# A change to a kernel

A Trainium2 kernel in Tile for eight cores. Each change is traced through the code before it is run; then its result is given, and at the end why.

## The inputs

From the reference program:

~~~python
D_MODEL = 1024
BATCH = 1
SEQ = 512
DEPTH = 1
ATT_PATTERNS = ((128, 1), (512, 4), (2048, 16))
ATT_GROUPS = len(ATT_PATTERNS)
ATT_HEADS = 8
ATT_HEAD_DIM = 64
ATT_WIDTH = ATT_HEADS * ATT_HEAD_DIM
ATT_BLOCK = 128
RWKV_WIDTH = D_MODEL
RWKV_HEAD_DIM = 64
RWKV_HEADS = RWKV_WIDTH // RWKV_HEAD_DIM
DECAY_LORA = 64
AAA_LORA = 64
GATE_LORA = 160
D_FF = 2816
CONV_WIDTH = 3
N_BRANCHES = 2
ATT_IN = ATT_GROUPS * 3 * ATT_WIDTH
RWKV_IN = 3 * RWKV_WIDTH + DECAY_LORA + AAA_LORA + GATE_LORA
GATE_IN = N_BRANCHES * D_MODEL
N_IN = ATT_IN + RWKV_IN + GATE_IN
RMS_EPS = 1e-6
GN_EPS = 64e-5
kernel_name = 'hybrid_dilated_attn_rwkv7_convffn_adaln'
_drawn_inputs = setup_float32
def setup_float32(seed: int = 0) -> dict:
    key = jax.random.key(0)
    ks = iter(jax.random.split(key, 32))
    f32 = jnp.float32
    L, D, C = DEPTH, D_MODEL, RWKV_WIDTH
    def nrm(shape, scale):
        return jax.random.normal(next(ks), shape, f32) * scale
    ramp = (jnp.arange(C, dtype=f32) / (C - 1)) ** 0.85
    inputs = {}
    inputs['x'] = nrm((BATCH, SEQ, D), 1.0)
    inputs['c'] = nrm((BATCH, D), 1.0)
    inputs['w_ada'] = nrm((L, D, 6 * D), 0.3 * D ** -0.5)
    inputs['b_ada'] = nrm((L, 6 * D), 0.02)
    inputs['norm1_w'] = 1.0 + nrm((L, D), 0.05)
    inputs['w_in'] = nrm((L, D, N_IN), D ** -0.5)
    inputs['b_gate'] = nrm((L, GATE_IN), 0.1)
    inputs['mu_shift'] = jax.random.uniform(next(ks), (L, RWKV_IN), f32)
    inputs['w0'] = -6.5 + 5.0 * ramp + nrm((L, C), 0.1)
    inputs['w2'] = nrm((L, DECAY_LORA, C), 0.1 * DECAY_LORA ** -0.5)
    inputs['a0'] = nrm((L, C), 0.1)
    inputs['a2'] = nrm((L, AAA_LORA, C), AAA_LORA ** -0.5)
    inputs['g2'] = nrm((L, GATE_LORA, C), GATE_LORA ** -0.5)
    inputs['k_k'] = 0.85 + nrm((L, C), 0.05)
    inputs['k_a'] = 1.0 + nrm((L, C), 0.05)
    inputs['r_k'] = nrm((L, RWKV_HEADS, RWKV_HEAD_DIM), 0.1)
    inputs['lnx_w'] = 1.0 + nrm((L, C), 0.05)
    inputs['lnx_b'] = nrm((L, C), 0.02)
    inputs['w_att_out'] = nrm((L, ATT_WIDTH, D), ATT_WIDTH ** -0.5)
    inputs['w_rwkv_out'] = nrm((L, C, D), C ** -0.5)
    inputs['w_o'] = nrm((L, D, D), D ** -0.5)
    inputs['norm2_w'] = 1.0 + nrm((L, D), 0.05)
    inputs['w_up'] = nrm((L, D, 2 * D_FF), D ** -0.5)
    inputs['conv_w'] = nrm((L, CONV_WIDTH, 2 * D_FF), CONV_WIDTH ** -0.5)
    inputs['conv_b'] = nrm((L, 2 * D_FF), 0.02)
    inputs['w_down'] = nrm((L, D_FF, D), D_FF ** -0.5)
    inputs['norm_f_w'] = 1.0 + nrm((D,), 0.05)
    return inputs
def setup_float32(seed=0):
    import zlib
    import numpy as np
    out = dict(_drawn_inputs(seed))
    spreads = {}
    factors = {'b_ada': 3.007,
     'norm1_w': 5.862,
     'b_gate': 8.0,
     'w2': 64.0,
     'a0': 8.0,
     'k_k': 200.0,
     'k_a': 7.638,
     'lnx_w': 200.0,
     'lnx_b': 200.0,
     'norm2_w': 29.544,
     'conv_b': 64.0,
     'w0': 6.216}
    for name, (base, spread) in spreads.items():
        noise = np.random.default_rng([zlib.crc32(name.encode()), seed]).standard_normal(out[name].shape)
        drawn = base * np.exp(spread * noise) if base else spread * noise
        out[name] = __import__('jax').numpy.asarray(drawn.astype(out[name].dtype))
    for name, factor in factors.items():
        out[name] = (out[name] * factor).astype(out[name].dtype)
    return out
def setup_inputs():
    return {k: jnp.asarray(v).astype(jnp.bfloat16) for k, v in setup_float32(0).items()}
~~~

## The kernel

This version passes the check below. Parts that the changes do not touch are left out, as marked.

~~~python
import concourse.bass as bass
from concourse import mybir
BF = mybir.dt.bfloat16
F32 = mybir.dt.float32
AF = mybir.ActivationFunctionType
ALU = mybir.AluOpType
AX = mybir.AxisListType
PSUM = bass.MemoryType.PSUM
GROUPS = [list(range(8))]
ALL = ("core_a", "core_b", "hbm")
ATT_IN = 4608
LOW = ATT_IN + 3072
GATE = LOW + 288
NEG = -1.0e9
def input_shard_spec():
    s = {n: (None, ALL) for n in ("w0", "a0", "k_k", "k_a", "lnx_w", "lnx_b", "b_gate")}
    s["r_k"] = (None, ALL, None)
    s["w2"] = (None, None, ALL)
    s["a2"] = (None, None, ALL)
    s["g2"] = (None, None, ALL)
    s["w_down"] = (None, ALL, None)
    return s
def kernel(tc, ins, outs):
    nc = tc.nc
    pid = nc.partition_id()
    out = outs[0]
    V, S, P, T = nc.vector, nc.scalar, nc.gpsimd, nc.tensor
    mm = T.matmul
    def after(b, a):
        tc.add_manual_dep(b.ins, a.ins.name, mybir.DependencyInfo(mybir.DependencyClass.NoSync, mybir.DependencyReason.DATA), reason="engine order")
    def bc(ap, axis, n):
        a = ap.unsqueeze(axis)
        shp = list(a.shape)
        shp[axis] = n
        return a.to_broadcast(shp)
    with tc.sbuf_pool(name="sb", bufs=1) as sb, tc.tile_pool(name="wk", bufs=2) as wk, \
            tc.tile_pool(name="psa", bufs=4, space=PSUM) as psa, \
            tc.tile_pool(name="psr", bufs=4, space=PSUM) as psr:
        def pA():
            return psa.tile([128, 512], F32, name="pa", tag="pa")
        def pR():
            return psr.tile([128, 512], F32, name="pr", tag="pr")
        w_in = ins["w_in"]
        ident = sb.tile([128, 128], BF, name="ident")
        P.memset(ident[:], 0.0)
        P.affine_select(out=ident[:], in_=ident[:], compare_op=ALU.not_equal, fill=1.0, base=0, pattern=[[-1, 128]], channel_multiplier=1)
        mhalf = sb.tile([128, 4], F32, name="mhalf")
        P.memset(mhalf[:], -0.5)
        pw_ = psa.tile([128, 512], F32, name="pa", tag="pa")
        rowc = sb.tile([8, 128], BF, name="rowc")
        nc.sync.dma_start(out=rowc[:], in_=ins["c"][0].rearrange("(t p) -> t p", p=128))
        wad1 = sb.tile([128, 8, 256], BF, name="wad1", tag="wad1")
        nc.sync.dma_start(out=wad1[:], in_=ins["w_ada"][0, :, bass.ds(pid * 256, 256)].rearrange("(k p) c -> p k c", p=128))
        xt = sb.tile([128, 4, 1024], BF, name="xt", tag="xt")
# ... lines 55 to 57 left out
        rowA = sb.tile([64, 128], BF, name="rowA")
# ... lines 59 to 61 left out
        rowB = sb.tile([10, 128], BF, name="rowB")
        rowD = sb.tile([5, 128], BF, name="rowD")
# ... lines 64 to 67 left out
        def wtile(name, n):
            return sb.tile([128, 8, n], BF, name=name, tag=name)
        def wload(t, col, n, dyn):
            off = (pid * dyn + col) if dyn else col
            return nc.sync.dma_start(out=t[:], in_=w_in[0, :, bass.ds(off, n)].rearrange("(k p) c -> p k c", p=128))
        wlo = wtile("wlo", 288)
        wk_ = wtile("wkk", 128)
        wr_ = wtile("wrr", 128)
        wv_ = wtile("wvv", 128)
        wload(wlo, LOW, 288, 0)
        nc.sync.dma_start(out=rowB[4:7, :], in_=mu_s[0:3072].rearrange("(t q) -> t q", t=3)[:, bass.ds(pid * 128, 128)])
        nc.sync.dma_start(out=rowB[7:9, :], in_=mu_s[3072:3328].rearrange("(t p) -> t p", p=128))
        nc.sync.dma_start(out=rowB[9:10, 0:32], in_=mu_s[3328:3360].rearrange("(t p) -> t p", p=32))
        w2a2 = sb.tile([128, 128], BF, name="w2a2")
        g2 = sb.tile([128, 2, 128], BF, name="g2")
        wat = sb.tile([128, 8, 9, 64], BF, name="wat", tag="wat")
        wg_ = wtile("wgt", 256)
        wad2 = sb.tile([128, 8, 512], BF, name="wad2", tag="wad2")
        xo = sb.tile([64, 1024], BF, name="xo")
        wao = sb.tile([64, 8, 1024], BF, name="wao", tag="wao")
        wro = sb.tile([128, 8, 1024], BF, name="wro")
        def late_loads():
            i_wk = wload(wk_, ATT_IN + 1024, 128, 128)
            def ld(**k):
                after(nc.sync.dma_start(**k), i_wk)
            ld(out=w2a2[0:64, :], in_=ins["w2"][0])
            ld(out=w2a2[64:128, :], in_=ins["a2"][0])
            after(wload(wr_, ATT_IN, 128, 128), i_wk)
            after(wload(wv_, ATT_IN + 2048, 128, 128), i_wk)
            for gs in (0, 1, 3, 4, 6, 7, 2, 5, 8):
                ld(out=wat[:, :, gs, :], in_=w_in[0, :, bass.ds(pid * 64 + gs * 512, 64)].rearrange("(k p) c -> p k c", p=128))
            ld(out=g2[:, 0, :], in_=ins["g2"][0, 0:128, :])
            ld(out=g2[0:32, 1, :], in_=ins["g2"][0, 128:160, :])
            after(wload(wg_, GATE, 256, 256), i_wk)
            ld(out=wad2[:], in_=ins["w_ada"][0, :, bass.ds(pid * 512 + 2048, 512)].rearrange("(k p) c -> p k c", p=128))
            ld(out=xo[:], in_=ins["x"][0, bass.ds(pid * 64, 64), :])
            ld(out=wao[:], in_=ins["w_att_out"][0].rearrange("(k p) c -> p k c", p=64))
            for q in range(4):
                i_wro = nc.sync.dma_start(out=wro[:, 2 * q:2 * q + 2, :], in_=ins["w_rwkv_out"][0, 256 * q:256 * q + 256, :].rearrange("(k p) c -> p k c", p=128))
                after(i_wro, i_wk)
            return i_wro
        dmy = sb.tile([128, 1], F32, name="dmy")
        V.memset(dmy[:], 0.0)
        S.activation(dmy[:], dmy[:], AF.Tanh)
        ptc = psr.tile([128, 8], BF, name="pr", tag="pr")
        i_ptc = T.transpose(ptc[:], rowc[:], ident[0:8, 0:8])
        for i in range(24):
            i_warm = mm(pw_[:, 0:128], ident[:], ident[:], start=True, stop=True)
            after(i_warm, i_ptc)
        crow = sb.tile([128, 8], BF, name="crow")
        i_crow = V.tensor_copy(crow[:], ptc[:])
        pins = {}
        def ada(wt, n, nm, stream=None, gate=None):
            ps = pR()
            for t in range(n):
                for k in range(8):
                    i = mm(ps[:, t:t + 1], wt[:, k, 128 * t:128 * t + 128], crow[:, k:k + 1], start=(k == 0), stop=(k == 7))
                    after(i, i_warm)
            mine = sb.tile([128, n], F32, name=nm + "m")
            i_mine = V.tensor_copy(mine[:], ps[:, 0:n])
            every = sb.tile([128, 8, n], F32, name=nm + "e")
            with tc.collective(replica_groups=GROUPS, shared_outs=[every[:]], sems=1, stream=stream) as cc:
                (rs,) = cc.sems
                inc = cc.remote_dma_broadcast_einops(every[:], mine[:], remote_sem=rs, repeat="R p f -> S p R f")
                if gate is not None:
                    i_gate = P.tensor_copy(gate, mine[:, 0:1])
                    pins.update(mine=i_mine, gate=i_gate)
                cc.wait_inc(rs, inc, acquire=[every[:]])
            return every
        ad1 = ada(wad1, 2, "ad1", None, wk_[:, 0, 0:1])
        i_wro = late_loads()
        def ldl(**k):
            after(nc.sync.dma_start(**k), i_wro)
        ptA = psr.tile([128, 64], BF, name="pr", tag="pr")
        T.transpose(ptA[:], rowA[:], ident[0:64, 0:64])
        colA = sb.tile([128, 64], F32, name="colA")
        after(V.tensor_copy(colA[:], ptA[:]), pins["mine"])
# ... lines 145 to 147 left out
        ada1 = sb.tile([128, 16], F32, name="ada1")
        V.tensor_tensor(ada1[:], ad1[:].rearrange("p r f -> p (r f)"), bada[:, 0:16], op=ALU.add)
        sh1 = ada1[:, 0:8]
        s1 = sb.tile([128, 8], F32, name="s1")
        i_s1 = V.scalar_tensor_tensor(s1[:], ada1[:, 8:16], 1.0, n1w, ALU.add, ALU.mult)
        ss = sb.tile([128, 5], F32, name="ss")
        rs1 = sb.tile([128, 4], F32, name="rs1")
        xn = sb.tile([128, 4, 1024], BF, name="xn", tag="xn")
        def sq_act(a, c0, c1, o):
            j = wk.tile([128, 1024], BF, name="junk", tag="th")
            return S.activation(j[:, c0:c1], xt[:, a, c0:c1], AF.Square, accum_out=ss[:, o:o + 1])
        def sq_dve(a, c0, c1, o):
            j = wk.tile([128, 1024], BF, name="junk", tag="th")
            return V.scalar_tensor_tensor(j[:, c0:c1], xt[:, a, c0:c1], 1.0, xt[:, a, c0:c1], ALU.mult, ALU.mult, accum_out=ss[:, o:o + 1])
        def rsq(a, n):
            c = slice(a, a + n)
            V.tensor_scalar(ss[:, c], ss[:, c], 1.0 / 1024, 1e-6, op0=ALU.mult, op1=ALU.add)
            return P.tensor_tensor(rs1[:, c], ss[:, c], mhalf[:, 0:n], op=ALU.pow)
        hTp = sb.tile([128, 8, 520], BF, name="hT", tag="hT")
        V.memset(hTp[:, :, 7:8], 0.0)
        hT = hTp[:, :, 8:520]
        pts = [[psa.tile([128, 4, 256], BF, name="pa", tag="pa") for _ in range(2)] for _ in range(2)]
        def flip(a):
            i = V.tensor_scalar(xn[:, a, :], xt[:, a, :], rs1[:, a:a + 1], None, op0=ALU.mult)
            for kk in range(8):
                T.transpose(pts[a // 2][kk // 4][:, kk % 4, 128 * (a % 2):128 * (a % 2) + 128], xn[:, a, 128 * kk:128 * kk + 128], ident[:])
            mm(pw_[:], ident[:], xn[:, a, 0:512], start=True, stop=True)
            return i
        sq_act(0, 0, 1024, 0)
        i1 = sq_dve(1, 0, 1024, 1)
# ... lines 178 to 192 left out
        for hf in range(2):
            for kk in range(8):
                src = pts[hf][kk // 4][:, kk % 4, :]
                dst = hT[:, kk, 256 * hf:256 * hf + 256]
                if kk in (1, 4, 6):
                    S.activation(dst, src, AF.Identity, scale=s1[:, kk:kk + 1], bias=sh1[:, kk:kk + 1])
                else:
                    i_ev = V.tensor_scalar(dst, src, s1[:, kk:kk + 1], sh1[:, kk:kk + 1], op0=ALU.mult, op1=ALU.add)
        class Later:
            def __getattr__(self, n):
                f = getattr(nc.gpsimd, n)
                def g(*a, **k):
                    i = f(*a, **k)
                    after(i, i_rs)
                    return i
                return g
        P = Later()
        for i, n in ((0, "lnx_w"), (1, "lnx_b")):
            P.dma_start(out=rowD[i:i + 1, :], in_=ins[n][0].rearrange("(t p) -> t p", p=128))
        P.dma_start(out=rowD[2:3, :], in_=ins["r_k"][0].rearrange("h e -> (h e)").rearrange("(t p) -> t p", p=128))
        P.dma_start(out=rowD[3:5, :], in_=ins["b_gate"][0].rearrange("(t p) -> t p", p=128))
        gneps = sb.tile([128, 3], F32, name="gneps")
# ... lines 215 to 217 left out
        bones = sb.tile([128, 128], BF, name="bones")
# ... lines 219 to 221 left out
        ones = sb.tile([128, 128], BF, name="ones")
        P.memset(ones[:], 1.0)
        i64 = sb.tile([128, 64], BF, name="i64")
        after(V.tensor_tensor(i64[:], ident[:, 0:64], ident[:, 64:128], op=ALU.add), i_ev)
        nident = sb.tile([128, 128], BF, name="nident")
        P.tensor_scalar(nident[:], ident[:], -1.0, None, op0=ALU.mult)
        cmat = sb.tile([128, 128], BF, name="cmat")
        after(V.scalar_tensor_tensor(cmat[:], bones[:], -1.0 / 64, ident[:], ALU.mult, ALU.add), i_ev)
        def sel(t, pat, base, cm, fill, op=ALU.is_ge):
            P.affine_select(out=t, in_=t, compare_op=op, fill=fill, base=base, pattern=pat, channel_multiplier=cm)
        mNU = sb.tile([128, 64], BF, name="mNU")
        mNL = sb.tile([128, 64], BF, name="mNL")
        mIU = sb.tile([128, 64], BF, name="mIU")
# ... lines 235 to 242 left out
        lv1 = sb.tile([128, 64], BF, name="lv1")
        lvt = {}
        for b in (1, 1, 2, 4, 8, 16, 32):
            n = 64 // b
            m2 = wk.tile([128, 128], BF, name="m2", tag="m2")
# ... lines 248 to 258 left out
            m = sb.tile([128, 64], BF, name=f"lvt{b}")
            P.tensor_tensor(m[:], m2[:, 0:64], m2[:, 64:128], op=ALU.add)
            lvt[b] = m
        nlv1 = sb.tile([128, 64], BF, name="nlv1")
        P.tensor_scalar(nlv1[:], lv1[:], -1.0, None, op0=ALU.mult)
        mC = sb.tile([128, 128], BF, name="mC")
        mCt = sb.tile([128, 128], BF, name="mCt")
        mB = sb.tile([128, 128], BF, name="mB")
        mBt = sb.tile([128, 128], BF, name="mBt")
# ... lines 268 to 271 left out
        e4 = sb.tile([4, 128], BF, name="e4")
        P.memset(e4[:], 0.0)
        sel(e4[:].rearrange("p (n r) -> p n r", r=4), [[0, 32], [-1, 4]], 0, 1, 1.0, ALU.not_equal)
        scm = sb.tile([128, 8, 64], BF, name="scm")
        P.memset(scm[:], 1.0)
        P.memset(scm[:, :, 0:1], 0.0)
        P = nc.gpsimd
        ptB = psr.tile([128, 16], BF, name="pr", tag="pr")
        T.transpose(ptB[:, 0:10], rowB[:], ident[0:10, 0:10])
        pvf = sb.tile([128, 10], F32, name="colB")
        after(V.tensor_copy(pvf[:], ptB[:, 0:10]), i_ev)
        mu = pvf[:, 4:10]
        omu = sb.tile([128, 6], F32, name="omu")
        V.tensor_scalar(omu[:], mu, -1.0, 1.0, op0=ALU.mult, op1=ALU.add)
        hw0 = sb.tile([128, 5], F32, name="hw0")
# ... lines 287 to 289 left out
        V.tensor_scalar(hw0[:, 4:5], pvf[:, 2:3], 0.5, None, op0=ALU.mult)
        def proj(ps, w, M):
            for k in range(8):
                mm(ps[0:M, :], w(k), hT[:, k, :], start=(k == 0), stop=(k == 7))
        def shifted(w, M, i, nm):
            ps = (pA if i > 3 else pR)()
            proj(ps, w, M)
            z = sb.tile([128, 512], BF, name=nm)
            S.activation(z[0:M, :], ps[0:M, :], AF.Identity, scale=omu[0:M, i:i + 1])
            V.scalar_tensor_tensor(z[0:M, 1:512], ps[0:M, 0:511], mu[0:M, i:i + 1], z[0:M, 1:512], ALU.mult, ALU.add)
            return z
# ... lines 301 to 303 left out
        sq = sb.tile([128, 512], BF, name="sq")
# ... lines 305 to 311 left out
        zgs = sb.tile([128, 2, 64], BF, name="zgs")
        zga = sb.tile([128, 8, 2, 64], BF, name="zga")
        V.memset(zgs[:], 0.0)
        i_zg = []
        for j, (c0, M) in enumerate(((128, 128), (256, 32))):
# ... lines 317 to 328 left out
        thw = sb.tile([128, 512], F32, name="thw", tag="thw")
        S.activation(thw[:], pw[:], AF.Tanh, scale=0.5, bias=hw0[:, 0:1])
        tha = sb.tile([128, 512], BF, name="tha")
# ... lines 332 to 336 left out
        CD = -0.5 * 0.6065306597126334
        V.tensor_scalar(thw[:], thw[:], CD, CD, op0=ALU.mult, op1=ALU.add)
        L = sb.tile([128, 512], F32, name="L", tag="L")
        V.tensor_tensor_scan(L[:], scm[:].rearrange("p a b -> p (a b)"), thw[:], 0.0, ALU.mult, ALU.add)
        rn = sb.tile([128, 512], F32, name="rn", tag="rn")
        after(S.activation(rn[:], pn[:], AF.Ln, bias=gneps[:, 2:3]), i_tab)
        i_rn = S.activation(rn[:], rn[:], AF.Exp, scale=-0.5)
        kn = sb.tile([128, 512], BF, name="kn", tag="kn")
# ... lines 345 to 347 left out
        eL = sb.tile([128, 8, 65], F32, name="eL")
# ... lines 349 to 351 left out
        emL = sb.tile([128, 512], BF, name="emL")
        S.activation(emL[:], L[:], AF.Exp, scale=-1.0)
        kmod = sb.tile([128, 512], BF, name="kmod")
        V.tensor_scalar(kmod[:], tha[:], hw0[:, 2:3], hw0[:, 3:4], op0=ALU.mult, op1=ALU.add)
        V.tensor_tensor(kmod[:], kmod[:], zk[:], op=ALU.mult)
        asg = sb.tile([128, 512], BF, name="asg")
        V.tensor_scalar(asg[:], tha[:], hw0[:, 4:5], hw0[:, 4:5], op0=ALU.mult, op1=ALU.add)
        def c8(t):
            return t[:].rearrange("p (a b) -> p a b", a=8)
        at = sb.tile([128, 8, 64], BF, name="at", tag="at")
        bt = sb.tile([128, 8, 64], BF, name="bt", tag="bt")
        kt = sb.tile([128, 8, 64], BF, name="kt", tag="kt")
        P.tensor_tensor(kt[:], c8(kmod), c8(emL), op=ALU.mult)
        rt = sb.tile([128, 8, 64], BF, name="rt", tag="rt")
# ... lines 366 to 369 left out
        ptD = psr.tile([128, 8], BF, name="pr", tag="pr")
        T.transpose(ptD[:, 0:5], rowD[:], ident[0:5, 0:5])
        colD = sb.tile([128, 5], F32, name="colD")
        V.tensor_copy(colD[:], ptD[:, 0:5])
        hbg = sb.tile([128, 2], F32, name="hbg")
        V.tensor_scalar(hbg[:], colD[:, 3:5], 0.5, None, op0=ALU.mult)
        rk = sb.tile([128, 512], BF, name="rk")
        P.tensor_tensor(rk[:], zr[:], kmod[:], op=ALU.mult)
        bonr = sb.tile([128, 128], BF, name="bonr")
        P.tensor_scalar(bonr[:], bones[:], colD[:, 2:3], None, op0=ALU.mult)
        HR = [slice(0, 64), slice(64, 128)]
        def pair(dst, lhs, rhs, cs=range(8), start=True, stop=True):
            for c in cs:
                for h in range(2):
                    r = HR[h]
                    mm(dst(r, c), lhs(r, c), rhs(r, c), start=start, stop=stop)
        def g3(t):
            return lambda r, c: t[r, c, :]
        HC = [(range(0, 4), slice(0, 4)), (range(4, 8), slice(4, 8))]
        i64b = bc(i64[:], 1, 4)
        def half():
            ps = pR()
            return ps[:, 0:256].rearrange("p (a b) -> p a b", b=64)
        def big(nm, w=64):
            return sb.tile([128, 8, w], BF, name=nm)
        N = big("Nu")
        Tm = [wk.tile([128, 8, 64], BF, name="Tm", tag="Tm")]
        Qm = [wk.tile([128, 8, 64], BF, name="Qm", tag="Qm")]
        Nb = {2: big("N2")}
        for i in range(2):
            t = wk.tile([128, 2, 8, 64], BF, name=f"Nb{i}", tag=f"cf{i}")
            Nb[4 << (2 * i)], Nb[8 << (2 * i)] = t[:, 0], t[:, 1]
        for cs, cl in HC:
# ... lines 403 to 413 left out
        for b in (4, 8, 16, 32):
            P.tensor_tensor(Nb[b], N[:], bc(lvt[b][:], 1, 8), op=ALU.mult)
        def copied(dst, src, on):
            if on == 0:
                S.activation(dst, src, AF.Copy)
            else:
                V.tensor_copy(dst, src)
# ... lines 421 to 428 left out
        def c3(ps):
            return ps[:].rearrange("p (a b) -> p a b", b=64)
        def transposed(dst, src, scale=1.0):
            ps = psr.tile([128, 8, 64], BF, name="pr", tag="pr")
            for c in range(8):
                for h in range(2):
                    r = HR[h]
                    T.transpose(ps[r, c, :], src[r, c, :], ident[r, r])
            S.activation(dst, ps[:], AF.Copy, scale=scale)
        def masked(t, l, r, m):
            p3 = c3(pR())
            pair(lambda q, c: p3[q, c, :], g3(l), g3(r))
            S.activation(t[:], p3, AF.Copy)
            P.tensor_tensor(t[:], t[:], bc(m[:], 1, 8), op=ALU.mult)
        def side2():
            pv = c3(pR())
            pair(lambda r, c: pv[r, c, :], g3(zv3), lambda r, c: cmat[r, r])
            S.activation(vT[:], pv, AF.Copy)
            masked(AkT, kt, at, mNU)
        def side4():
            transposed(aT[:, :, 0:64], at, -1.0)
            transposed(bT[:], bt)
        def side8():
            transposed(kT[:], kt)
            masked(AbR, bt, rt, mIU)
        def side16():
            masked(AkR, kt, rt, mIU)
            z3 = c3(pR())
            pair(lambda r, c: z3[r, c, :], g3(AkT), g3(vT))
            S.activation(aT[:, :, 64:128], z3, AF.Copy)
        for b in (2, 4, 8, 16, 32):
            T0, Q0 = Tm[-1], Qm[-1]
            Tn = wk.tile([128, 8, 64], BF, name="Tm", tag="Tm")
            Qn = wk.tile([128, 8, 64], BF, name="Qm", tag="Qm")
            X = wk.tile([128, 8, 64], BF, name="X", tag="X")
            for hf, (cs, cl) in enumerate(HC):
                o = cs[0]
                x3 = half()
                pair(lambda r, c: x3[r, c - o, :], g3(Nb[b]), g3(T0), cs)
                copied(X[:, cl, :], x3, hf)
            if b < 32:
                for hf, (cs, cl) in enumerate(HC):
                    o = cs[0]
                    t3 = half()
                    pair(lambda r, c: t3[r, c - o, :], g3(Q0), g3(X), cs)
                    V.tensor_tensor(Tn[:, cl, :], t3, T0[:, cl, :], op=ALU.add)
            for hf, (cs, cl) in enumerate(HC):
                o = cs[0]
                q3 = half()
                for c in cs:
                    for h in range(2):
                        r = HR[h]
                        mm(q3[r, c - o, :], X[r, c, :], Q0[r, c, :], start=True, stop=False)
                        mm(q3[r, c - o, :], ident[r, r], Q0[r, c, :], start=False, stop=True)
                copied(Qn[:, cl, :], q3, 0)
            if b < 32:
                (side2, side4, side8, side16)[(2, 4, 8, 16).index(b)]()
            Tm.append(Tn)
            Qm.append(Qn)
        Qf = Qm[-1]
        UW = sb.tile([128, 8, 128], BF, name="UW", tag="UW")
        U = lambda r, c: UW[r, c, 0:64]
        W = lambda r, c: UW[r, c, 64:128]
        MT = big("MT")
        RT = big("RT")
        Sb = big("Sb")
        GP = sb.tile([128, 8, 64], F32, name="GP")
        ys = []
        for hf, (cs, cl) in enumerate(HC):
            o = cs[0]
            pu = pR()
            u3 = pu[:].rearrange("p (a b) -> p a b", b=128)
            pair(lambda r, c: u3[r, c - o, :], g3(Qf), g3(aT), cs)
            copied(UW[:, cl, 64:128], u3[:, :, 64:128], 1)
            copied(UW[:, cl, 0:64], u3[:, :, 0:64], 0)
            G3 = half()
            for c in cs:
                for h in range(2):
                    r = HR[h]
                    mm(G3[r, c - o, :], bT[r, c, :], W(r, c), start=True, stop=False)
                    mm(G3[r, c - o, :], kT[r, c, :], vT[r, c, :], start=False, stop=True)
            V.tensor_tensor(GP[:, cl, :], G3, eL[:, cl, 64:65].to_broadcast([128, 4, 64]), op=ALU.mult)
            m3 = half()
            pair(lambda r, c: m3[r, c - o, :], U, g3(bT), cs)
            V.tensor_tensor(MT[:, cl, :], m3, i64b, op=ALU.add)
            r3 = half()
# ... lines 515 to 520 left out
        V.tensor_copy(Sb[:, 1, :], GP[:, 0, :])
        for hf, (cs, cl) in enumerate(HC):
            o = cs[0]
            for c in cs:
                if c in (0, 7):
                    continue
                C3 = pR()
                for h in range(2):
                    r = HR[h]
                    mm(C3[r, 0:64], MT[r, c, :], Sb[r, c, :], start=True, stop=True)
                V.scalar_tensor_tensor(Sb[:, c + 1, :], C3[:, 0:64], eL[:, c, 64:65], GP[:, c, :], ALU.mult, ALU.add)
            y3 = half()
# ... lines 533 to 537 left out
            for c in cs:
                for h in range(2):
                    r = HR[h]
                    if c > 0:
                        mm(y3[r, c - o, :], Sb[r, c, :], RT[r, c, :], start=False, stop=(c == cs[-1]))
            ys.append(y3)
        qa = sb.tile([64, 3, 512], BF, name="qa")
        ka = sb.tile([64, 3, 512], BF, name="ka")
        for g in range(3):
            ps = pA()
            proj(ps, lambda k: wat[:, k, 3 * g:3 * g + 2, :], 128)
            S.activation(qa[0:64, g, :], ps[0:64, :], AF.Copy, scale=0.125)
            S.activation(ka[0:64, g, :], ps[64:128, :], AF.Copy)
        va = sb.tile([128, 12, 128], BF, name="va", tag="va")
        P.memset(va[:, :, 64:128], 1.0)
        def gsl(ap2, g, i):
            if g == 0:
                return ap2[:, 128 * i:128 * i + 128]
            return ap2.rearrange("p (a r) -> p r a", r=4)[:, i, :]
        for q in range(3):
            ps = pA()
            for i in range(4):
                for k in range(8):
                    mm(ps[:, 64 * i:64 * i + 64], gsl(hT[:, k, :], q, i), wat[:, k, 3 * q + 2, :], start=(k == 0), stop=(k == 7))
            S.activation(va[:, 4 * q:4 * q + 4, 0:64], ps[:, 0:256].rearrange("p (a b) -> p a b", b=64), AF.Copy)
        pe4 = pA()
        mm(pe4[:, 0:128], e4[:], e4[:], start=True, stop=True)
        V.tensor_scalar(mB[:], pe4[:, 0:128], -NEG, NEG, op0=ALU.mult, op1=ALU.add)
        V.tensor_tensor(mBt[:], mB[:], mCt[:], op=ALU.min)
        V.tensor_tensor(mB[:], mB[:], mC[:], op=ALU.min)
        pgt = pA()
        pg3 = pgt[:].rearrange("p (r f) -> p r f", r=8)
        mm(pg3, g2[:, 0, :], zga[:, :, 0, :], start=True, stop=False)
        mm(pg3, g2[0:32, 1, :], zga[0:32, :, 1, :], start=False, stop=True)
        gsb = sb.tile([128, 512], BF, name="gsb")
        S.activation(gsb[:], pgt[:], AF.Copy)
        pb = pA()
        mm(pb[:], bonr[:], rk[:], start=True, stop=True)
        bon = sb.tile([128, 512], BF, name="bon")
        V.tensor_tensor(bon[:], pb[:], zv[:], op=ALU.mult)
        P.tensor_scalar(bon[:], bon[:], colD[:, 1:2], None, op0=ALU.add)
        P.tensor_tensor(bon[:], bon[:], gsb[:], op=ALU.mult)
        P.tensor_scalar(gsb[:], gsb[:], colD[:, 0:1], None, op0=ALU.mult)
        def a2a(dst, src, pat, stream=None):
            with tc.collective(replica_groups=GROUPS, shared_outs=[dst], sems=1, stream=stream) as cc:
                (rs,) = cc.sems
                inc = cc.remote_dma_broadcast_einops(dst, src, remote_sem=rs, rearrange=pat)
                cc.wait_inc(rs, inc, acquire=[dst])
        tiles = [[(0, i, i) for i in range(4)], [(0, i, i - 1) for i in range(1, 4)],
                 [(1, i, i) for i in range(4)], [(2, i, i) for i in range(4)]]
        def scores(ti, tl, tm):
            ps = pA()
            n = len(tl)
            m = ((mCt, mC), (mC, mCt))[ti == 1] if ti < 3 else (mBt, mB)
            mm(ps[:, 0:128 * n].rearrange("p (a b) -> p a b", b=128), ident[:], bc(m[0 if tm else 1][:], 1, n), start=True, stop=False)
            for j, (g, i, kk) in enumerate(tl):
                q_, k_ = gsl(qa[:, g, :], g, i), gsl(ka[:, g, :], g, kk)
                mm(ps[:, 128 * j:128 * j + 128], k_ if tm else q_, q_ if tm else k_, start=False, stop=(j == n - 1 and not tm))
            return ps
        mx = sb.tile([128, 16], BF, name="mx")
        for ti, tl in enumerate(tiles):
            ps = scores(ti, tl, False)
            n = len(tl)
            V.tensor_reduce(mx[:, 4 * ti + 4 - n:4 * ti + 4], ps[:, 0:128 * n].rearrange("p (a b) -> p a b", b=128), axis=AX.X, op=ALU.max)
        V.tensor_tensor(mx[:, 1:4], mx[:, 1:4], mx[:, 5:8], op=ALU.max)
        V.tensor_tensor(mx[:, 8:12], mx[:, 8:12], mx[:, 12:16], op=ALU.max)
        prow = [pA() for _ in range(2)]
        for g, c0 in ((0, 0), (1, 8)):
            for i in range(4):
                mm(gsl(prow[g][0:1, :], g, i), mx[:, c0 + i:c0 + i + 1], nident[:], start=True, stop=True)
        mrow = sb.tile([1, 512], BF, name="mrow")
        S.activation(mrow[:], prow[0][0:1, :], AF.Copy)
        V.tensor_tensor(mrow[:], prow[1][0:1, :], mrow[:], op=ALU.min)
        po = pA()
        for ti, tl in enumerate(tiles):
            ps = scores(ti, tl, True)
            n = len(tl)
            for j, (g, i, kk) in enumerate(tl):
                mm(ps[:, 128 * j:128 * j + 128], ones[0:1, :], gsl(mrow[0:1, :], g, i), start=False, stop=(j == n - 1))
            p = sb.tile([128, 4, 128], BF, name=f"pT{ti}")
            S.activation(p[:, 0:n, :], ps[:, 0:128 * n].rearrange("p (a b) -> p a b", b=128), AF.Exp)
            for j, (g, i, kk) in enumerate(tl):
                mm(gsl(po[:], g, i), va[:, 4 * g + kk, :], p[:, j, :], start=(ti == 0 and j == 0), stop=(ti == 3 and j == 3))
        den = sb.tile([64, 512], F32, name="den")
        S.activation(den[:], po[64:128, :], AF.Ln)
        i_den = S.activation(den[:], den[:], AF.Exp, scale=-1.0)
        oat = sb.tile([64, 512], BF, name="oat")
        V.tensor_tensor(oat[:], po[0:64, :], den[:], op=ALU.mult)
        oar = sb.tile([64, 8, 64], BF, name="oar")
        a2a(oar[:], oat[:].rearrange("p (s f) -> p s f", s=8), "R p S f -> S p R f", "side")
        orw = sb.tile([128, 512], BF, name="orw")
        rst = sb.tile([128, 512], F32, name="rst", tag="rn")
        ysq = sb.tile([128, 512], BF, name="ysq")
        yg = sb.tile([128, 512], F32, name="yg", tag="L")
        for hf in range(2):
            t = slice(256 * hf, 256 * hf + 256)
            yf = ys[hf].rearrange("p a b -> p (a b)")
            S.activation(ysq[:, t], yf, AF.Square)
            pvr = pR()
            mm(pvr[:, 0:256], bones[:], ysq[:, t], start=True, stop=True)
            V.tensor_tensor(yg[:, t], yf, gsb[:, t], op=ALU.mult)
            S.activation(rst[:, t], pvr[:, 0:256], AF.Ln, scale=1.0 / 64, bias=gneps[:, 0:1])
            i_gn = S.activation(rst[:, t], rst[:, t], AF.Exp, scale=-0.5)
            V.tensor_tensor(yg[:, t], yg[:, t], rst[:, t], op=ALU.mult)
            V.tensor_tensor(orw[:, t], yg[:, t], bon[:, t], op=ALU.add)
        gts = sb.tile([128, 8, 2, 64], BF, name="gts")
        gtr = sb.tile([128, 8, 2, 64], BF, name="gtr")
        for t in range(2):
            ps = pA()
            proj(ps, lambda k: wg_[:, k, 128 * t:128 * t + 128], 128)
            i_gts = S.activation(gts[:, :, t, :], ps[:].rearrange("p (s f) -> p s f", s=8), AF.Tanh, scale=0.5, bias=hbg[:, t:t + 1])
            after(i_gts, i_gn)
            after(i_gts, i_den)
        a2a(gtr[:], gts[:], "R p S t f -> S p R t f", "side")
        ad2 = ada(wad2, 4, "ad2", "side")
        ada2 = sb.tile([128, 32], F32, name="ada2")
        V.tensor_tensor(ada2[:], ad2[:].rearrange("p r f -> p (r f)"), bada[:, 16:48], op=ALU.add)
        gt1h = sb.tile([128, 8], F32, name="gt1h")
        V.tensor_scalar(gt1h[:], ada2[:, 0:8], 0.5, None, op0=ALU.mult)
        sh2 = ada2[:, 8:16]
        s2 = sb.tile([128, 8], F32, name="s2")
# ... lines 659 to 663 left out
        for q in range(4):
            wo.append(sb.tile([128, 2, 1024], BF, name=f"wo{q}", tag=("wad1", "wgt", "wlo", "wo3")[q]))
            ldl(out=wo[q][:], in_=ins["w_o"][0, 256 * q:256 * q + 256, :].rearrange("(k p) c -> p k c", p=128))
        wup = sb.tile([128, 8, 2, 352], BF, name="wup", tag="wat")
        for hf in range(2):
            ldl(out=wup[:, :, hf, :], in_=ins["w_up"][0, :, bass.ds(pid * 352 + hf * 2816, 352)].rearrange("(k p) c -> p k c", p=128))
        wdn = sb.tile([128, 3, 1024], BF, name="wdn", tag="xn")
        ldl(out=wdn[:, 0:2, :], in_=ins["w_down"][0, 0:256, :].rearrange("(k p) c -> p k c", p=128))
        ldl(out=wdn[0:96, 2, :], in_=ins["w_down"][0, 256:352, :])
        rowC = sb.tile([24, 128], BF, name="rowC")
        V.memset(rowC[:], 0.0)
        for hf in range(2):
# ... lines 676 to 682 left out
        nfb = sb.tile([64, 1024], BF, name="nfb")
        ldl(out=nfb[:], in_=ins["norm_f_w"][:].partition_broadcast(64))
        xoT = sb.tile([128, 8, 64], F32, name="xoT")
        pt = psa.tile([128, 8, 64], BF, name="pa", tag="pa")
# ... lines 687 to 689 left out
        orr = sb.tile([128, 8, 64], BF, name="orr")
# ... lines 691 to 697 left out
        za = sb.tile([128, 8, 64], BF, name="za", tag="at")
# ... lines 699 to 704 left out
        zz = sb.tile([128, 8, 64], BF, name="zz", tag="bt")
        V.scalar_tensor_tensor(zz[:], gflat[:, 8:16, :], 1.0, yr3, ALU.add, ALU.mult)
        V.tensor_tensor(zz[:], zz[:], za[:], op=ALU.add)
        pw2 = pR()
        w3 = c3(pw2)
        for d in range(8):
            for k in range(8):
                mm(w3[:, d, :], wo[k // 2][:, k % 2, 128 * d:128 * d + 128], zz[:, k, :], start=(k == 0), stop=(k == 7))
        x2 = sb.tile([128, 8, 64], F32, name="x2", tag="thw")
        x2s = sb.tile([128, 8, 64], BF, name="x2s", tag="kt")
        xs = sb.tile([128, 8, 64], F32, name="xs", tag="L")
        pn2 = pR()
        for hf in range(2):
            dl = slice(4 * hf, 4 * hf + 4)
            V.tensor_tensor(x2[:, dl, :], w3[:, dl, :], bc(gt1h[:, dl], 2, 64), op=ALU.mult)
            V.tensor_tensor(x2[:, dl, :], x2[:, dl, :], xoT[:, dl, :], op=ALU.add)
            S.activation(x2s[:, dl, :], x2[:, dl, :], AF.Square)
            for k in range(4 * hf, 4 * hf + 4):
                mm(pn2[:, 0:64], ones[:], x2s[:, k, :], start=(k == 0), stop=(k == 7))
            V.tensor_tensor(xs[:, dl, :], x2[:, dl, :], bc(s2[:, dl], 2, 64), op=ALU.mult)
        r2 = sb.tile([128, 64], F32, name="r2")
        after(S.activation(r2[:], pn2[:, 0:64], AF.Ln, scale=1.0 / 1024, bias=gneps[:, 1:2]), i_tab2)
        i_r2 = S.activation(r2[:], r2[:], AF.Exp, scale=-0.5)
        after(S.preload_act_table_set("exp_and_others"), i_r2)
        V.tensor_tensor(xs[:], xs[:], bc(r2[:], 1, 8), op=ALU.mult)
        h2 = sb.tile([128, 8, 64], BF, name="h2")
        V.tensor_tensor(h2[:], xs[:], bc(sh2, 2, 64), op=ALU.add)
        h2a = sb.tile([128, 8, 8, 64], BF, name="h2a", tag="xt")
        with tc.collective(replica_groups=GROUPS, shared_outs=[h2a[:]], sems=1) as cc:
            (rs,) = cc.sems
            inc = cc.remote_dma_broadcast_einops(h2a[:], h2[:], remote_sem=rs, repeat="R p k f -> S p R k f")
            cc.wait_inc(rs, inc, acquire=[h2a[:]])
        x2h = sb.tile([128, 8, 64], BF, name="x2h", tag="rt")
        x2l = sb.tile([128, 8, 64], BF, name="x2l", tag="kn")
        P.tensor_copy(x2h[:], x2[:])
        P.tensor_tensor(x2l[:], x2[:], x2h[:], op=ALU.subtract)
        pf = [pR(), pR()]
        for d in range(8):
            o = pf[d // 4][0:64, 128 * (d % 4):128 * (d % 4) + 128]
            mm(o, x2h[:, d, :], ident[:], start=(d % 4 == 0), stop=False)
            mm(o, x2l[:, d, :], ident[:], start=False, stop=False)
        ptC = psr.tile([128, 24], BF, name="pr", tag="pr")
        T.transpose(ptC[:], rowC[:], ident[0:24, 0:24])
        cv = sb.tile([128, 24], F32, name="cv")
        V.tensor_copy(cv[:], ptC[:])
        def cvp(hf, m, j):
            return 12 * hf + (8 + j if m == 2 else 6 + m if j == 3 else 2 * j + m)
        MS = [128, 128, 96]
        act = sb.tile([128, 3, 512], BF, name="act", tag="va")
        for m in range(3):
            M = MS[m]
            u = []
            for hf in range(2):
                ps = pA()
                for k in range(8):
                    mm(ps[0:M, :].rearrange("p (r f) -> p r f", r=8), wup[:, k, hf, 128 * m:128 * m + M], h2a[:, :, k, :], start=(k == 0), stop=(k == 7))
                cf = wk.tile([128, 512], F32, name=f"cf{hf}", tag=f"cf{hf}")
                w_ = lambda j: cv[0:M, cvp(hf, m, j):cvp(hf, m, j) + 1]
                S.activation(cf[0:M, :], ps[0:M, :], AF.Identity, scale=w_(2), bias=w_(3))
                V.scalar_tensor_tensor(cf[0:M, 1:512], ps[0:M, 0:511], w_(1), cf[0:M, 1:512], ALU.mult, ALU.add)
                V.scalar_tensor_tensor(cf[0:M, 2:512], ps[0:M, 0:510], w_(0), cf[0:M, 2:512], ALU.mult, ALU.add)
                u.append(cf)
            th = wk.tile([128, 512], F32, name="th", tag="th")
            S.activation(th[0:M, :], u[0][0:M, :], AF.Tanh, scale=0.5)
            P.tensor_scalar(th[0:M, :], th[0:M, :], 0.5, 0.5, op0=ALU.mult, op1=ALU.add)
            P.tensor_tensor(th[0:M, :], th[0:M, :], u[0][0:M, :], op=ALU.mult)
            V.tensor_tensor(act[0:M, m, :], th[0:M, :], u[1][0:M, :], op=ALU.mult)
        fsb = sb.tile([128, 2, 8, 4, 64], BF, name="fsb", tag="wad2")
        frb = sb.tile([128, 2, 8, 4, 64], BF, name="frb", tag="hT")
        for hf in range(2):
            fs = fsb[:, hf]
            fr = frb[:, hf]
            for d4 in range(4):
                d = 4 * hf + d4
                ps = pA()
                for m in range(3):
                    mm(ps[:], wdn[0:MS[m], m, 128 * d:128 * d + 128], act[0:MS[m], m, :], start=(m == 0), stop=(m == 2))
                src = ps[:].rearrange("p (s f) -> p s f", s=8)
                if d % 2 == 0:
                    S.activation(fs[:, :, d4, :], src, AF.Identity, scale=gt2[:, d:d + 1])
                else:
                    V.tensor_scalar(fs[:, :, d4, :], src, gt2[:, d:d + 1], None, op0=ALU.mult)
            a2a(fr, fs, "R p S d f -> S p R d f")
            for d4 in range(4):
                o = pf[hf][0:64, 128 * d4:128 * d4 + 128]
                for r in range(8):
                    mm(o, fr[:, r, d4, :], ident[:], start=False, stop=(r == 7 and d4 == 3))
        sf = sb.tile([64, 4], F32, name="sf")
        for hf in range(2):
            j = wk.tile([64, 512], BF, name="junkf", tag="junkf")
            S.activation(j[:], pf[hf][0:64, :], AF.Square, accum_out=sf[:, hf:hf + 1])
        P.tensor_tensor(sf[:, 2:3], sf[:, 0:1], sf[:, 1:2], op=ALU.add)
        P.tensor_scalar(sf[:, 2:3], sf[:, 2:3], 1.0 / 1024, 1e-6, op0=ALU.mult, op1=ALU.add)
        P.tensor_tensor(sf[:, 3:4], sf[:, 2:3], mhalf[0:64, 0:1], op=ALU.pow)
        fo = sb.tile([64, 1024], BF, name="fo", tag="UW")
        for hf in range(2):
            V.scalar_tensor_tensor(fo[:, 512 * hf:512 * hf + 512], pf[hf][0:64, :], sf[:, 3:4], nfb[:, 512 * hf:512 * hf + 512], ALU.mult, ALU.mult)
        fa = sb.tile([64, 2, 8, 512], BF, name="fa", tag="wao")
# ... lines 803 to 807 left out
        for hf in range(2):
            nc.sync.dma_start(out=out[0].rearrange("(r p) d -> p r d", p=64)[:, :, 512 * hf:512 * hf + 512], in_=fa[:, hf])
~~~

## The check

Each version is built for the chip and then run in the instruction-level simulator with its race detector on. The run must end, and the outputs must be finite and agree with the reference within bounds. A version can fail by a data race, a semaphore race, a deadlock, NaN or inf, wrong values, a read of memory that it has not written, or a refusal by the build. The simulator fills memory that was never written with NaN and refuses most reads of bytes that still belong to an earlier tile. Tile gives a tile its slot at its first write; tiles of one tag take their slots in the order in which the code first writes them, while other ready work may be reordered; a deadlock over slots is found when the kernel is built.

## Change 1, to the kernel above

~~~diff
--- before.py
+++ after.py
@@ -94,8 +94,8 @@
             ld(out=w2a2[64:128, :], in_=ins["a2"][0])
             after(wload(wr_, ATT_IN, 128, 128), i_wk)
             after(wload(wv_, ATT_IN + 2048, 128, 128), i_wk)
-            for gs in (0, 1, 3, 4, 6, 7, 2, 5, 8):
-                ld(out=wat[:, :, gs, :], in_=w_in[0, :, bass.ds(pid * 64 + gs * 512, 64)].rearrange("(k p) c -> p k c", p=128))
+            for gi, gs in enumerate((0, 1, 3, 4, 6, 7, 2, 5, 8)):
+                ld(out=wat[:, :, gi, :], in_=w_in[0, :, bass.ds(pid * 64 + gs * 512, 64)].rearrange("(k p) c -> p k c", p=128))
             ld(out=g2[:, 0, :], in_=ins["g2"][0, 0:128, :])
             ld(out=g2[0:32, 1, :], in_=ins["g2"][0, 128:160, :])
             after(wload(wg_, GATE, 256, 256), i_wk)
@@ -111,8 +111,8 @@
         S.activation(dmy[:], dmy[:], AF.Tanh)
         ptc = psr.tile([128, 8], BF, name="pr", tag="pr")
         i_ptc = T.transpose(ptc[:], rowc[:], ident[0:8, 0:8])
-        for i in range(24):
-            i_warm = mm(pw_[:, 0:128], ident[:], ident[:], start=True, stop=True)
+        for i in range(9):
+            i_warm = mm(pw_[:].rearrange("p (a b) -> p a b", b=128), ident[:], bc(ident[:], 1, 4), start=True, stop=True)
             after(i_warm, i_ptc)
         crow = sb.tile([128, 8], BF, name="crow")
         i_crow = V.tensor_copy(crow[:], ptc[:])
@@ -171,7 +171,8 @@
             i = V.tensor_scalar(xn[:, a, :], xt[:, a, :], rs1[:, a:a + 1], None, op0=ALU.mult)
             for kk in range(8):
                 T.transpose(pts[a // 2][kk // 4][:, kk % 4, 128 * (a % 2):128 * (a % 2) + 128], xn[:, a, 128 * kk:128 * kk + 128], ident[:])
-            mm(pw_[:], ident[:], xn[:, a, 0:512], start=True, stop=True)
+            for c in range(2):
+                mm(pw_[:], ident[:], xn[:, a, 512 * c:512 * c + 512], start=True, stop=True)
             return i
         sq_act(0, 0, 1024, 0)
         i1 = sq_dve(1, 0, 1024, 1)
@@ -472,6 +473,8 @@
                     t3 = half()
                     pair(lambda r, c: t3[r, c - o, :], g3(Q0), g3(X), cs)
                     V.tensor_tensor(Tn[:, cl, :], t3, T0[:, cl, :], op=ALU.add)
+            if b > 2:
+                (side2, side4, side8, side16)[(4, 8, 16, 32).index(b)]()
             for hf, (cs, cl) in enumerate(HC):
                 o = cs[0]
                 q3 = half()
@@ -480,9 +483,7 @@
                         r = HR[h]
                         mm(q3[r, c - o, :], X[r, c, :], Q0[r, c, :], start=True, stop=False)
                         mm(q3[r, c - o, :], ident[r, r], Q0[r, c, :], start=False, stop=True)
-                copied(Qn[:, cl, :], q3, 0)
-            if b < 32:
-                (side2, side4, side8, side16)[(2, 4, 8, 16).index(b)]()
+                copied(Qn[:, cl, :], q3, hf)
             Tm.append(Tn)
             Qm.append(Qn)
         Qf = Qm[-1]
@@ -545,7 +546,7 @@
         ka = sb.tile([64, 3, 512], BF, name="ka")
         for g in range(3):
             ps = pA()
-            proj(ps, lambda k: wat[:, k, 3 * g:3 * g + 2, :], 128)
+            proj(ps, lambda k: wat[:, k, 2 * g:2 * g + 2, :], 128)
             S.activation(qa[0:64, g, :], ps[0:64, :], AF.Copy, scale=0.125)
             S.activation(ka[0:64, g, :], ps[64:128, :], AF.Copy)
         va = sb.tile([128, 12, 128], BF, name="va", tag="va")
@@ -554,12 +555,17 @@
             if g == 0:
                 return ap2[:, 128 * i:128 * i + 128]
             return ap2.rearrange("p (a r) -> p r a", r=4)[:, i, :]
-        for q in range(3):
+        vch = sb.tile([128, 2, 512], BF, name="vch")
+        for j, M in ((0, 128), (1, 64)):
             ps = pA()
+            proj(ps, lambda k: wat[:, k, 6 + 2 * j:6 + 2 * j + M // 64, :], M)
+            S.activation(vch[0:M, j, :], ps[0:M, :], AF.Copy)
+        pva = psa.tile([128, 12, 64], BF, name="pa", tag="pa")
+        for g in range(3):
+            r = slice(64 * (g % 2), 64 * (g % 2) + 64)
             for i in range(4):
-                for k in range(8):
-                    mm(ps[:, 64 * i:64 * i + 64], gsl(hT[:, k, :], q, i), wat[:, k, 3 * q + 2, :], start=(k == 0), stop=(k == 7))
-            S.activation(va[:, 4 * q:4 * q + 4, 0:64], ps[:, 0:256].rearrange("p (a b) -> p a b", b=64), AF.Copy)
+                T.transpose(pva[:, 4 * g + i, :], gsl(vch[r, g // 2, :], g, i), ident[r, r])
+        V.tensor_copy(va[:, :, 0:64], pva[:])
         pe4 = pA()
         mm(pe4[:, 0:128], e4[:], e4[:], start=True, stop=True)
         V.tensor_scalar(mB[:], pe4[:, 0:128], -NEG, NEG, op0=ALU.mult, op1=ALU.add)
@@ -583,6 +589,21 @@
                 (rs,) = cc.sems
                 inc = cc.remote_dma_broadcast_einops(dst, src, remote_sem=rs, rearrange=pat)
                 cc.wait_inc(rs, inc, acquire=[dst])
+        orw = sb.tile([128, 512], BF, name="orw")
+        rst = sb.tile([128, 512], F32, name="rst", tag="rn")
+        ysq = sb.tile([128, 512], BF, name="ysq")
+        yg = sb.tile([128, 512], F32, name="yg", tag="L")
+        for hf in range(2):
+            t = slice(256 * hf, 256 * hf + 256)
+            yf = ys[hf].rearrange("p a b -> p (a b)")
+            S.activation(ysq[:, t], yf, AF.Square)
+            pvr = pR()
+            mm(pvr[:, 0:256], bones[:], ysq[:, t], start=True, stop=True)
+            V.tensor_tensor(yg[:, t], yf, gsb[:, t], op=ALU.mult)
+            S.activation(rst[:, t], pvr[:, 0:256], AF.Ln, scale=1.0 / 64, bias=gneps[:, 0:1])
+            i_gn = S.activation(rst[:, t], rst[:, t], AF.Exp, scale=-0.5)
+            V.tensor_tensor(yg[:, t], yg[:, t], rst[:, t], op=ALU.mult)
+            V.tensor_tensor(orw[:, t], yg[:, t], bon[:, t], op=ALU.add)
         tiles = [[(0, i, i) for i in range(4)], [(0, i, i - 1) for i in range(1, 4)],
                  [(1, i, i) for i in range(4)], [(2, i, i) for i in range(4)]]
         def scores(ti, tl, tm):
@@ -625,21 +646,6 @@
         V.tensor_tensor(oat[:], po[0:64, :], den[:], op=ALU.mult)
         oar = sb.tile([64, 8, 64], BF, name="oar")
         a2a(oar[:], oat[:].rearrange("p (s f) -> p s f", s=8), "R p S f -> S p R f", "side")
-        orw = sb.tile([128, 512], BF, name="orw")
-        rst = sb.tile([128, 512], F32, name="rst", tag="rn")
-        ysq = sb.tile([128, 512], BF, name="ysq")
-        yg = sb.tile([128, 512], F32, name="yg", tag="L")
-        for hf in range(2):
-            t = slice(256 * hf, 256 * hf + 256)
-            yf = ys[hf].rearrange("p a b -> p (a b)")
-            S.activation(ysq[:, t], yf, AF.Square)
-            pvr = pR()
-            mm(pvr[:, 0:256], bones[:], ysq[:, t], start=True, stop=True)
-            V.tensor_tensor(yg[:, t], yf, gsb[:, t], op=ALU.mult)
-            S.activation(rst[:, t], pvr[:, 0:256], AF.Ln, scale=1.0 / 64, bias=gneps[:, 0:1])
-            i_gn = S.activation(rst[:, t], rst[:, t], AF.Exp, scale=-0.5)
-            V.tensor_tensor(yg[:, t], yg[:, t], rst[:, t], op=ALU.mult)
-            V.tensor_tensor(orw[:, t], yg[:, t], bon[:, t], op=ALU.add)
         gts = sb.tile([128, 8, 2, 64], BF, name="gts")
         gtr = sb.tile([128, 8, 2, 64], BF, name="gtr")
         for t in range(2):
@@ -729,6 +735,9 @@
         V.tensor_tensor(xs[:], xs[:], bc(r2[:], 1, 8), op=ALU.mult)
         h2 = sb.tile([128, 8, 64], BF, name="h2")
         V.tensor_tensor(h2[:], xs[:], bc(sh2, 2, 64), op=ALU.add)
+        pdm = pA()
+        for i in range(8):
+            mm(pdm[:], ident[:], h2[:].rearrange("p a b -> p (a b)"), start=True, stop=True)
         h2a = sb.tile([128, 8, 8, 64], BF, name="h2a", tag="xt")
         with tc.collective(replica_groups=GROUPS, shared_outs=[h2a[:]], sems=1) as cc:
             (rs,) = cc.sems
@@ -746,7 +755,8 @@
         ptC = psr.tile([128, 24], BF, name="pr", tag="pr")
         T.transpose(ptC[:], rowC[:], ident[0:24, 0:24])
         cv = sb.tile([128, 24], F32, name="cv")
-        V.tensor_copy(cv[:], ptC[:])
+        V.tensor_copy(cv[:, 0:12], ptC[:, 0:12])
+        V.tensor_scalar(cv[:, 12:24], ptC[:, 12:24], 0.5, None, op0=ALU.mult)
         def cvp(hf, m, j):
             return 12 * hf + (8 + j if m == 2 else 6 + m if j == 3 else 2 * j + m)
         MS = [128, 128, 96]
@@ -766,8 +776,11 @@
                 u.append(cf)
             th = wk.tile([128, 512], F32, name="th", tag="th")
             S.activation(th[0:M, :], u[0][0:M, :], AF.Tanh, scale=0.5)
-            P.tensor_scalar(th[0:M, :], th[0:M, :], 0.5, 0.5, op0=ALU.mult, op1=ALU.add)
-            P.tensor_tensor(th[0:M, :], th[0:M, :], u[0][0:M, :], op=ALU.mult)
+            if m < 2:
+                P.tensor_tensor(th[0:M, :], th[0:M, :], u[0][0:M, :], op=ALU.mult)
+                P.tensor_tensor(th[0:M, :], th[0:M, :], u[0][0:M, :], op=ALU.add)
+            else:
+                V.scalar_tensor_tensor(th[0:M, :], th[0:M, :], 1.0, u[0][0:M, :], ALU.add, ALU.mult)
             V.tensor_tensor(act[0:M, m, :], th[0:M, :], u[1][0:M, :], op=ALU.mult)
         fsb = sb.tile([128, 2, 8, 4, 64], BF, name="fsb", tag="wad2")
         frb = sb.tile([128, 2, 8, 4, 64], BF, name="frb", tag="hT")
~~~

### Trace

1. The diff in order.
 - `wat`: slot index becomes `gi`, the load order.
 - Warm-up: 24 matmuls of 128 columns become 9 of 512 columns, all in `pw_` (tag "pa").
 - `flip`: one extra matmul into `pw_`.
 - Triangular loop: `side2..side16` move from b = 2..16 to b = 4..32, before `q3`; `copied(Qn, ..., hf)` puts the second half on Vector.
 - q/k projections read `wat[2g:2g+2]`.
 - v: new SBUF `vch`, new PSUM `pva` (tag "pa"), 12 transposes, one Vector copy to `va`.
 - The group-norm block moves ahead of the scores (tags "rn", "L", "pr").
 - `pdm`: 8 dummy matmuls (tag "pa").
 - `cv`: columns 12 to 23 are halved.
 - Gating: the affine op on `th` is replaced.

2. `wat`. The tuple (0, 1, 3, 4, 6, 7, 2, 5, 8) with gi 0..8 puts q0,k0,q1,k1,q2,k2 in slots 0..5 and v0,v1,v2 in 6..8. Reads: g=0 takes 0:2, g=1 takes 2:4, g=2 takes 4:6, each a q,k pair. For v, j=0 takes 6:8 with M=128 and j=1 takes 8:9 with M=64. All nine slots are loaded and no old `3 * q + 2` reader is left on the printed lines. The indices agree.

3. Warm-up. `pw_[:]` viewed as [128,4,128] is 512 fp32, exactly one bank. The moving operand `bc(ident[:], 1, 4)` is a step-0 read of 512 columns, and each matmul has `start=True`. `ident` is written by the gpsimd memset and affine_select above. The last `i_warm` still exists for `ada`. Closed.

4. `flip`. Columns 0:512 and 512:1024 of `xn[:, a, :]` were both written by the tensor_scalar on the first line of `flip`. Could the second write hold the slot longer and starve `pts`? With `pw_` and four `pts` there are five tiles over four slots; `pts[1][1]` can take a slot of `pts[0]`, whose evacuations need only flips 0 and 1. The extra matmul follows the old one in the same place in TensorE order and adds no new waiter. `pw_` is never read. Closed.

5. Sides. First trip b=2: none. b=4: `side2` gives `vT` and `AkT`; b=8: `side4`; b=16: `side8`; b=32: `side16`, reading `AkT` and `vT` from b=4. Readers of `aT`, `bT`, `kT`, `vT` stand after the loop (`pair(... g3(Qf), g3(aT) ...)`). Does any side's "pr" tile meet a full pool? `x3` and `t3` halves are drained by copies and adds that precede the side in the code, and each side tile is drained by its own Scalar copy, so four slots turn over. Vector may read PSUM for `copied(..., 1)` and writes bf16 to SBUF. Closed.

6. v projection. `proj(ps, ..., 128)` writes all 128 rows, copied to `vch[0:128, 0, :]`; j=1 writes `vch[0:64, 1, :]`. Readers: g=0 rows 0:64 of chunk 0 (v0); g=1 rows 64:128 of chunk 0 (v1); g=2 rows 0:64 of chunk 1 (v2). No unwritten row is read. `gsl` gives [64,128], contiguous or step 4; output [128,64] bf16 with matching input dtype. `pva` is 12*64*2 = 1536 bytes, one bank; each run is 64 elements on a 4-byte boundary, so the pair-of-slots transposing write lands correctly. Values are right.

7. Which parts of the array do those transposes use? g=0: contraction rows 0:64, identity `ident[0:64, 0:64]`. g=1: rows 64:128, `ident[64:128, 64:128]`. g=2: rows 0:64 again. Every output spans all 128 partitions, so all four quadrants of the one `pva` bank. Instructions 3 (g=0, i=3, columns 192:256) and 4 (g=1, i=0, columns 256:320) are neighbours on TensorE with disjoint row groups; 7 and 8 are another such pair.

8. Does anything order the two writes? The Trainium skill's PSUM page says different row tiles may not access one bank at the same time, that the ISA cannot restrict it, and that software must synchronise; two such writes of one tiling mode in one bank × quadrant raise `PSUM_COLLISION`. Its TensorE page describes matmuls on distinct row groups starting about 4 ns apart. Both writers are TensorE, so Tile gives queue order only, which is described as enough except across row tiles. Disjoint columns do not separate them, since a collision is per bank × quadrant.

9. Does an existing pattern show that this is handled? `pair` and `transposed` alternate `HR[0]` and `HR[1]`, but write `ps[r, c, :]`: row half 0 goes to partitions 0:64 and row half 1 to 64:128, different quadrants. `scores` mixes K=128, K=64 and K=1, all starting at row 0, so their rows overlap in the array. `pg3` mixes K=128 and K=32, also overlapping. None puts disjoint row groups into one quadrant; the `pva` loop is new in that, and no semaphore or dependency in the diff stands between g=0 and g=1. The suspicion stays open as a PSUM bank conflict.

10. Group-norm block. `gsb`, `bon`, `ys` and `gneps` all have writers above the new place. Tag "rn": `rn` then `rst`; tag "L": `L`, `yg`, then `xs`; first-write order is kept. `ys` holds two "pr" slots and `pvr` uses the others. `i_gn` is defined before `after(i_gts, i_gn)`. The edge runs forward, so no cycle appears.

11. `pdm`: 512 columns of `h2`, written on the line above; the tile is never read and frees its slot after the eight matmuls. Legal and harmless.

12. Gating. `cvp(1, m, j)` lies in 12..23 for all m, so taps and bias of `u[1]` are halved. For m<2: th*u0, then plus u0, gives (tanh+1)*u0; for m=2 `(th + 1.0) * u0` is the same. Times u1/2 equals the old 0.5*(tanh+1)*u0*u1. Gpsimd operands are SBUF. Closed. `vch` adds 2 KiB per partition; the total cannot be formed from the printed lines.

13. Weighing. Indices, values, slots and edges hold. The one fault met is the pair of neighbouring transposes from row halves 0:64 and 64:128 into the same quadrants of `pva`, without synchronisation; it is present on every schedule that keeps TensorE order. The remaining doubt is whether the detector counts the two writes as overlapping in time. The forecast is a bank conflict reported as a race.

Verdict before the run: it fails with a data race (chance of passing: 40 in 100).

### Result

The version failed with a data race.

~~~text
concourse.bass_interp.WorkerRaceCondition: Worker process crashed during simulation: 1 (exit code 1), 3 (exit code 1), 4 (exit code 1), 5 (exit code 1), 6 (exit code 1)
Worker 1 raised bass_rust.PsumBankConflict: PSUM bank conflict (core 0): PE WRITE(pa_1401) and the earlier PE WRITE(pa_1401) both use PSUM bank 0, partitions 0-31, and nothing orders them: the earlier instruction is PE instruction #1272 and engine PE is only synchronized with PE instructions through #1214. PSUM collision: two Tensor Engine matmuls from different row tiles (stationary operands at SBUF partitions 0 and 64, tiling mode 64x128) write the same PSUM bank quadrant (partitions 0-127 and 0-127) without ordering. The PE array runs different row tiles of one tiling mode concurrently; on  [cut]
Prior Instruction I-1405 :  PE Matmult out=[dt.bfloat16@pa_1401_set+192:[[768, 128], [1, 64]]] in=[dt.bfloat16@ident_113_set:[[128, 64], [1, 64]], dt.bfloat16@vch_1380_set+384:[[1024, 64], [1, 128]]] start_tensor_calc=True stop_tensor_calc=True is_transpose=True tile_size=(64, 128) tile_position=(0, 0) ldweights=False  layer=timed_kernel
Current Instruction I-1406 :  PE Matmult out=[dt.bfloat16@pa_1401_set+256:[[768, 128], [1, 64]]] in=[dt.bfloat16@ident_113_set+8256:[[128, 64], [1, 64]], dt.bfloat16@vch_1380_set+65536:[[1024, 64], [4, 128]]] start_tensor_calc=True stop_tensor_calc=True is_transpose=True tile_size=(64, 128) tile_position=(64, 0) ldweights=False  layer=timed_kernel
Prior Instruction Traceback:
File "kernel.py", line 567, in kernel
T.transpose(pva[:, 4 * g + i, :], gsl(vch[r, g // 2, :], g, i), ident[r, r])
Current Instruction Traceback:
File "kernel.py", line 
~~~

## Trying a fix

Steps 7 to 9 found it. Prior I-1405 is g=0, i=3 (element 192, rows 0:64, tile position (0, 0)); current I-1406 is g=1, i=0 (element 256, rows from 64, position (64, 0)). Both write the one bank of `pva`, named pa_1401, and only queue order joins them.

~~~diff
--- before.py
+++ after.py
@@ -561,10 +561,10 @@
             proj(ps, lambda k: wat[:, k, 6 + 2 * j:6 + 2 * j + M // 64, :], M)
             S.activation(vch[0:M, j, :], ps[0:M, :], AF.Copy)
-        pva = psa.tile([128, 12, 64], BF, name="pa", tag="pa")
         for g in range(3):
             r = slice(64 * (g % 2), 64 * (g % 2) + 64)
+            pva = psa.tile([128, 4, 64], BF, name="pa", tag="pa")
             for i in range(4):
-                T.transpose(pva[:, 4 * g + i, :], gsl(vch[r, g // 2, :], g, i), ident[r, r])
-        V.tensor_copy(va[:, :, 0:64], pva[:])
+                T.transpose(pva[:, i, :], gsl(vch[r, g // 2, :], g, i), ident[r, r])
+            V.tensor_copy(va[:, 4 * g:4 * g + 4, 0:64], pva[:])
         pe4 = pA()
         mm(pe4[:, 0:128], e4[:], e4[:], start=True, stop=True)
~~~

Each g gets its own PSUM tile, and two live tiles share no bank, so rows 0:64 and 64:128 never meet in one. A reused slot waits for the copy that drained it. Three "pa" tiles replace one, each drained by its own Vector copy over four slots, and the SBUF total is unchanged. The three copies fill all twelve blocks of `va`. The open risk is a later fault that the crash hid, in the moved group-norm block, `pdm` or the gating; the trace closed these. Chance of passing: 88 in 100.

The patched version passed the check.

The run confirms that one PSUM tile per g ends the conflict and that the rest of the change passes beside it, although no hunk was tested alone; the patched version was not run on a chip. The patch cures the fault and adds no wait inside a tile. It gives up the shared bank and the single copy to `va`. Giving `vch` a third block and copying v1 to its partitions 0:64, as `ka` is copied, would put all twelve transposes on one row tile; this was not run.

## Why change 1 failed

The rule comes from the Trainium skill's PSUM page: TensorE writes from different row tiles of one tiling mode may not reach one bank quadrant unordered, even in disjoint columns. Before the change the v projection contracted over all 128 rows of `hT`, so no two row tiles existed there.

A chip would probably raise the error too: that page reports error 1004 measured at four or more fp32 columns per matmul, and each transpose here fills 32 words per partition. These exact transposes were not run on a chip.

The trace in hindsight. Steps 7 and 8 decided it. Step 4 is false in "need only flips 0 and 1": the `pts[0]` evacuations also read `s1` and `sh1`, which come through `ada1` from the `ad1` collective. The slot finding there still stands, since the patched version keeps that line. Step 5 is too wide where it puts the readers of `vT` after the loop: `side16` reads `vT` inside it at b=32, as the same step says, and `side2` has written it at b=4. The first result settles step 13's doubt, whether the detector counts the two writes as overlapping. The 7 and 8 pair was not reported, since that run ended at the first conflict; the patched version separates it as well. Step 9's comparison covers printed lines alone. Step 12 formed no space total because lines are left out; the patched version leaves the SBUF tiles as they were and was built, so they fit.

To carry over. When a change packs transposes or matmuls that contract over fewer than 128 rows into one PSUM tile, list each one's operand start partition, row count and output quadrants; two from different row tiles of one tiling mode must not write the same bank quadrant with only queue order between them, even in disjoint columns.
